# A change to a kernel

A Trainium2 kernel in raw Bass. Each change is traced through the code before it is run; then its result is given, and at the end why.

## The inputs

From the reference program:

~~~python
D_MODEL = 1024
BATCH = 1
SEQ = 512
DEPTH = 2
CHUNK = 64
N_A_LAYERS = DEPTH // 2
N_B_LAYERS = DEPTH - N_A_LAYERS
MLA_HEADS = 8
Q_LORA = 384
KV_LORA = 256
NOPE_DIM = 128
ROPE_DIM = 64
V_DIM = 128
ROPE_THETA = 10000.0
Q_BLOCK = 128
B_HEADS = 16
B_HEAD_DIM = 64
LEFT_CHUNKS = 8
BAND = (LEFT_CHUNKS + 1) * CHUNK
MAX_REL = 256
REL_TABLE = MAX_REL + CHUNK
D_FF = -(-8 * D_MODEL // (3 * 256)) * 256
EPS = 1e-6
DEPTH_2 = 1
N_HEADS = 8
HEAD_DIM = 64
N_KV_GROUPS = 2
HEADS_PER_GROUP = N_HEADS // N_KV_GROUPS
ATTN_WIDTH = N_HEADS * HEAD_DIM
KV_WIDTH = N_KV_GROUPS * HEAD_DIM
CMP_BLOCK = 32
CMP_STRIDE = 16
CMP_HIDDEN = 128
SEL_BLOCK = 64
SEL_TOP = 16
WINDOW = 512
Q_CHUNK = 64
FORCE_BONUS = 1.0e4
NEG_INF = -1.0e30
CONV_CH = 512
CONV_WIDTH = 31
FFN_DIM = 2816
FFN_CONV_WIDTH = 3
NORM_EPS = 1e-6
IN_SIZES = (ATTN_WIDTH, KV_WIDTH, KV_WIDTH, KV_WIDTH, KV_WIDTH, KV_WIDTH, KV_WIDTH,
            3 * N_HEADS, 2 * CONV_CH, 2 * D_MODEL)
N_IN = sum(IN_SIZES)
def setup_inputs(seed=0):
    out = dict(first_inputs(seed))
    for name, value in second_inputs(seed + 1).items():
        if name != "x":
            out[name + "_2"] = value
    return out
def setup_inputs(seed=0):
    import zlib
    import numpy as np
    out = dict(_drawn_inputs(seed))
    spreads = {}
    factors = {'norm1_g_2': 4.783,
     'cmp_pe_k_2': 8.0,
     'cmp_pe_v_2': 7.585,
     'cmp_k_w1_2': 5.377,
     'cmp_k_w2_2': 5.47,
     'conv_dw_b_2': 8.0,
     'conv_ln_g_2': 5.845,
     'conv_ln_b_2': 22.098,
     'norm2_g_2': 2.827,
     'ffn_dw_b_2': 7.447}
    for name, (base, spread) in spreads.items():
        noise = np.random.default_rng([zlib.crc32(name.encode()), seed]).standard_normal(out[name].shape)
        drawn = base * np.exp(spread * noise) if base else spread * noise
        out[name] = __import__('jax').numpy.asarray(drawn.astype(out[name].dtype))
    for name, factor in factors.items():
        out[name] = (out[name] * factor).astype(out[name].dtype)
    return out
~~~

## The kernel

This version passes the check below. Parts that the changes do not touch are left out, as marked.

~~~python
import numpy as np
import concourse.bass as bass
from concourse import mybir
from concourse.alu_op_type import AluOpType as ALU
F32 = mybir.dt.float32
F32R = mybir.dt.float32r
I32 = mybir.dt.int32
ACT = mybir.ActivationFunctionType
AX = mybir.AxisListType
P = 128
T = 512
D = 1024
KD = D // P
FF = 2816
KF = FF // P
QL, KVL = 384, 256
HEADS_A, NOPE, ROPE = 8, 128, 64
PAIRS_B = 8
PAIRS_C = 4
QT = T // P
# ... lines 21 to 27 left out
HUGE = 3.0e38
# ... lines 29 to 31 left out
    at = 0
# ... lines 33 to 44 left out
        for half in range(2):
# ... lines 46 to 93 left out
        for half in range(2):
# ... lines 95 to 109 left out
    at, where = 0, {}
# ... lines 111 to 122 left out
def shape_constants():
    c = np.zeros((P, N_CONST), np.float32)
    def put(name, a):
        at, n = CONST_AT[name]
# ... lines 127 to 140 left out
    half = ROPE // 2
# ... lines 142 to 145 left out
class Signal:
    def __init__(self, nc, name, unit=1):
        self.sem, self.unit, self.value, self.after, self.known = nc.alloc_semaphore(name), unit, 0, {}, False
    def done(self, *keys):
        self.value += self.unit
        for key in keys:
            self.after[key] = self.value
        return self.sem, self.unit
    def at(self, key):
        return self.sem, self.after[key] if self.known else 1
# ... lines 156 to 158 left out
    def wait_ge(self, sem, value):
        return self
    def then_inc(self, sem, value):
        return self
# ... lines 163 to 166 left out
def build(nc, x_in, pos_in, stream, gains_in, consts_in, rel_in, w1_in, out):
    n_units = weight_units(None)[0]
    KB = 1024
    def sb(name, shape, offset, dt=F32):
        return nc.alloc_sbuf_tensor_at(name, shape, dt, offset=offset)
    X = 16512
    HH, HL = X + 16 * KB, X + 32 * KB
    WR = X + 48 * KB
    Y = WR + 24 * KB
    R = Y + 16 * KB
    C = R + 88 * KB
    x = sb("x", [P, KD, T], X)
    hh = sb("hh", [P, KD, T], HH, F32R)
    hl = sb("hl", [P, KD, T], HL, F32R)
    raw = [sb(f"raw{j}", [P, 1024], WR + 4 * KB * j) for j in range(2)]
    whi = [sb(f"whi{j}", [P, 1024], WR + 8 * KB + 4 * KB * j, F32R) for j in range(2)]
    wlo = [sb(f"wlo{j}", [P, 1024], WR + 16 * KB + 4 * KB * j, F32R) for j in range(2)]
# ... lines 184 to 203 left out
    h2h = sb("h2h", [P, KD, T], R2, F32R)
    h2l = sb("h2l", [P, KD, T], R2 + 16 * KB, F32R)
    R3 = R2 + 32 * KB
    qB = [sb(f"qB{b}", [P, T], R3 + 2 * KB * b) for b in range(2)]
    kB = [sb(f"kB{b}", [P, T], R3 + 4 * KB + 2 * KB * b) for b in range(2)]
    vB = [sb(f"vB{b}", [P, QT, P], R3 + 8 * KB + 2 * KB * b) for b in range(2)]
# ... lines 210 to 224 left out
    tmp = [sb(f"tmp{j}", [P, T], C + 2 * KB * j) for j in range(8)]
    rs = [sb(f"rs{j}", [P, T], C + 16 * KB + 2 * KB * ((j + 2) % 3)) for j in range(3)]
    C2 = C + 22 * KB
    n_fixed = CONST_AT["maskA"][0]
    cst = sb("cst", [P, n_fixed], C2)
# ... lines 230 to 233 left out
    stat = sb("stat", [P, 64], C3)
# ... lines 235 to 243 left out
    bank = [nc.alloc_psum_tensor(f"bank{j}", [P, T], F32) for j in range(8)]
    def cc(name, a=0, n=None):
        o, w = CONST_AT[name]
        return cst[:, o + a:o + a + (w if n is None else n)]
    def gg(name, k=0, n=1):
        return gn[:, GAIN_AT[name][0] + k:GAIN_AT[name][0] + k + n]
    ident, ones = cc("ident"), cc("ones")
# ... lines 251 to 257 left out
    out_put = Signal(nc, "out_stored", 16)
    w_hi, w_lo = Signal(nc, "weight_high"), Signal(nc, "weight_low")
    proj, summed = Signal(nc, "projected"), Signal(nc, "summed")
    scored, turned, mixed = Signal(nc, "scored"), Signal(nc, "transposed"), Signal(nc, "mixed")
    high, squared, expd = Signal(nc, "high_part"), Signal(nc, "squared"), Signal(nc, "exponent")
    spread, made = Signal(nc, "transposed_copied"), Signal(nc, "function_applied")
    evicted, low, stats = Signal(nc, "evicted"), Signal(nc, "low_part"), Signal(nc, "statistic")
    normed, joined, formed = Signal(nc, "normalised"), Signal(nc, "joined"), Signal(nc, "vector_formed")
    every = raw_in + x_got + bias_got + w1_got + [
# ... lines 267 to 272 stand in the diff
            e.dma_start(raw[u % 2][:, :], stream[u, :, :]).then_inc(*raw_in[u % 2].done(u))
    def round_unit(e):
        u = turn["act"]
        turn["act"] += 1
# ... lines 277 to 289 stand in the diff
        turn["pe"] += 1
# ... lines 291 to 297 stand in the diff
    def project(e, bk, hb, lb, key, ks=KD):
        u = next_unit(e)
        for k in range(ks):
            mm = product(e, u, k, bank[bk][:, :], hb[:, k, :], lb[:, k, :], k == 0, k == ks - 1)
        mm.then_inc(*proj.done(key, ("unit", u)))
    SPOT = {0: (0, 0), 2: (0, 128), 1: (1, 0), 3: (2, 0)}
    ORDER = (0, 2, 1, 3)
    PO = {0: 0, 1: 128, 2: 384, 3: 768}
    GROUPS = ((0, (0, 2)), (1, (1,)), (2, (3,)))
    def W(t):
        return (t + 1) * P
    def pe_scores(e, g, n, pieces):
        b, tiles = GROUPS[g]
        for t in tiles:
            for i, (qf, kf) in enumerate(pieces):
# ... lines 313 to 315 left out
    def dve_min(e, n, t, pb, st, bias, scale):
        b, c = SPOT[t]
        e.tensor_tensor_reduce(out=pb[:, PO[t]:PO[t] + W(t)], in0=bank[b][:, c:c + W(t)], in1=bias[:, T - W(t):T],
                               scale=-scale, scalar=HUGE, op0=ALU.add, op1=ALU.min,
                               accum_out=stat[:, st + t:st + t + 1]).then_inc(*stats.done((n, "min", t)))
# ... lines 321 to 328 left out
    def act_exp(e, n, pb, st):
        for t in ORDER:
            r = pb[:, PO[t]:PO[t] + W(t)]
            e.wait_ge(*stats.at((n, "min", t)))
            e.activation(r, r, ACT.Exp, scale=-1.0, bias=stat[:, st + t:st + t + 1],
                         accum_out=stat[:, st + 4 + t:st + 5 + t]).then_inc(*expd.done((n, t)))
    def dve_normalise(e, n, pb, st, gate=None):
        r = stat[:, st + 8:st + 12]
        e.wait_ge(*expd.at((n, ORDER[-1])))
        e.reciprocal(r, stat[:, st + 4:st + 8]).then_inc(*stats.done((n, "inv")))
        e.wait_ge(*stats.at((n, "inv")))
        if gate is not None:
            e.tensor_tensor(r, r, gate, ALU.mult).then_inc(*stats.done((n, "gated")))
            e.wait_ge(*stats.at((n, "gated")))
# ... lines 343 to 365 left out
    def pe_times_v(e, n, vf, r0, r1, first=True, last=True):
# ... lines 367 to 371 left out
    def pe_token_major(e, n, src, banks=(5, 6)):
# ... lines 373 to 384 left out
    def dve_scale(e, bk, r, dst, key):
        e.tensor_tensor(dst, bank[bk][:, :], r[:, :], ALU.mult).then_inc(*evicted.done(key))
    def act_square(e, dst, src, key):
        e.activation(dst[:, :], src, ACT.Square).then_inc(*squared.done(key))
    def pe_sum(e, bk, src, first, last, key):
        e.matmul(bank[bk][:, :], ones, src, start=first, stop=last).then_inc(*summed.done(key))
    def dve_mean(e, r, bk, n, key):
        e.wait_ge(*summed.at(key))
        e.tensor_scalar(r[:, :], bank[bk][:, :], 1.0 / n, EPS, ALU.mult, ALU.add).then_inc(*stats.done((key, "mean")))
    def act_root(e, r, key):
        e.wait_ge(*stats.at((key, "mean")))
        e.activation(r[:, :], r[:, :], ACT.Sqrt).then_inc(*made.done((key, "root")))
    def dve_inverse(e, r, key):
        e.wait_ge(*made.at((key, "root")))
        e.reciprocal(r[:, :], r[:, :]).then_inc(*stats.done((key, "inv")))
    def dve_low(e, lo, src, gain, hi, key):
        e.wait_ge(*high.at(key))
        e.scalar_tensor_tensor(lo, src, gain, hi.bitcast(F32), ALU.mult, ALU.subtract).then_inc(*low.done(key))
# ... lines 403 to 416 left out
            op = e.tensor_scalar(ang[:, :], ang[:, :], cc("inv"), None, ALU.mult)
        elif n in (2, 9):
            op = e.tensor_scalar(kk_[:, :], ang[:, :], float(1.0 / TWO_PI), 0.0 if n == 2 else 0.25, ALU.mult, ALU.add)
        elif n in (3, 10):
            op = e.tensor_scalar(kk_[:, :], kk_[:, :], MAGIC, None, ALU.add)
        elif n in (4, 11):
            op = e.tensor_scalar(kk_[:, :], kk_[:, :], -MAGIC, None, ALU.add)
        elif n in (5, 12):
            op = e.scalar_tensor_tensor(rr[:, :], kk_[:, :], -c1, ang[:, :], ALU.mult, ALU.add)
        elif n in (6, 13):
            op = e.scalar_tensor_tensor(rr[:, :], kk_[:, :], -c2, rr[:, :], ALU.mult, ALU.add)
        elif n in (7, 14):
# ... lines 429 to 701 left out
    def mla_dve(e):
# ... lines 703 to 706 left out
        dve_mean(e, rs[2], 7, KVL, ("a", 4))
        dve_inverse(e, rs[2], ("a", 4))
        e.wait_ge(*stats.at((("a", 4), "inv")))
# ... lines 710 to 712 left out
        for p in range(NA):
# ... lines 714 to 716 left out
                mla_unit_dve(e, 0, p + 1)
            mla_probs_dve(e, p, 1)
            dve_normalise(e, ("A", p, 1), probsA[1], 16)
            if more:
                mla_unit_dve(e, 1, p + 1)
            mla_out_dve(e, p, 0)
            if more:
                mla_unit_dve(e, 2, p + 1)
                mla_probs_dve(e, p + 1, 0)
# ... lines 726 to 732 stand in the diff
            e.wait_ge(*formed.at((key, "sq", m - 1)))
        e.tensor_tensor(tmp[7][:, :], tmp[7][:, :], tmp[m % 2][:, :], ALU.add).then_inc(*formed.done((key, "sq", m)))
    def square_tile(e, key, m, src):
        if m >= 3:
# ... lines 737 to 756 stand in the diff
        e.wait_ge(*summed.at((key, "tokens")))
        e.activation(stat[:, 12:16], bank[7][:, 0:QT], ACT.Sqrt, scale=1.0 / D, bias=cc("eps"))\
            .then_inc(*made.done((key, "root")))
# ... lines 760 to 768 stand in the diff
            if m >= 2:
                e.wait_ge(*evicted.at((key, m - 2)))
            project(e, m % 2, oh, ol, (key, m))
# ... lines 772 to 782 stand in the diff
            e.tensor_copy(y[:, m, :], bank[m % 2][:, :]).then_inc(*evicted.done((key, m)))
# ... lines 784 to 832 stand in the diff
                if (half, kk) == (0, 0):
                    e.wait_ge(*low.at((key, KF - 2)))
                if (half, kk) == (0, KF // 2 - 1):
                    e.wait_ge(*low.at((key, KF - 1)))
                end = kk == KF // 2 - 1
                for r, m in ([(r, m) for m in range(4) for r in range(2)] if end
                             else [(r, m) for r in range(2) for m in (2, 3, 0, 1)]):
                    if kk == 0 and r == 0 and half == 0 and m < 2:
                        e.wait_ge(*evicted.at((key, ("gate", "up")[m], KF - 1)))
                    mm = product(e, u, 4 * r + m, bank[4 * half + m][:, :], fh[:, 2 * kk + r, :], fl[:, 2 * kk + r, :],
                                 kk == 0 and r == 0, end and r == 1)
                    if end and r == 1:
                        mm.then_inc(*(proj.done((key, "down", 4 * half + m), ("unit", u)) if m == 3
                                      else proj.done((key, "down", 4 * half + m))))
                if not end:
                    mm.then_inc(*proj.done(("unit", u)))
        e.wait_ge(*evicted.at((key, "down", 5)))
# ... lines 850 to 859 stand in the diff
                        e.wait_ge(*(low.at((key, j - 1)) if r else formed.at((key, "product", j - 1))))
                    e.activation(tmp[4 + r][:, :], tmp[2 + r][:, :], ACT.Identity, scale=gg("fdw", (r * KF + j) * 3 + 2),
# ... lines 862 to 874 stand in the diff
                    e.wait_ge(*evicted.at((key, "down", mi)))
# ... lines 876 to 881 stand in the diff
            for r, part in enumerate(("gate", "up")):
                e.wait_ge(*proj.at((key, part, j)))
                if j and not conv:
                    e.wait_ge(*(low.at((key, j - 1)) if r else formed.at((key, "product", j - 1))))
                if j and conv:
                    e.wait_ge(*formed.at((key, part, j - 1)))
                dve_scale(e, b0 + r, rs[0], tmp[2 + r][:, :], (key, part, j))
                if conv:
                    u, acc = tmp[2 + r], tmp[4 + r]
                    e.wait_ge(*made.at((key, part, j)))
                    e.scalar_tensor_tensor(acc[:, 1:T], u[:, 0:T - 1], gg("fdw", (r * KF + j) * 3 + 1), acc[:, 1:T],
                                           ALU.mult, ALU.add).then_inc(*formed.done((key, part, j, 1)))
                    e.wait_ge(*formed.at((key, part, j, 1)))
                    e.scalar_tensor_tensor(acc[:, 2:T], u[:, 0:T - 2], gg("fdw", (r * KF + j) * 3), acc[:, 2:T],
                                           ALU.mult, ALU.add).then_inc(*formed.done((key, part, j)))
            g, u = (tmp[4], tmp[5]) if conv else (tmp[2], tmp[3])
            e.wait_ge(*made.at((key, "silu", j)))
            if conv:
                e.wait_ge(*formed.at((key, "up", j)))
            else:
                e.wait_ge(*evicted.at((key, "up", j)))
            e.tensor_tensor(u[:, :], u[:, :], g[:, :], ALU.mult).then_inc(*formed.done((key, "product", j)))
            e.wait_ge(*formed.at((key, "product", j)))
            e.tensor_scalar(fh[:, j, :], u[:, :], 1.0, None, ALU.mult).then_inc(*formed.done((key, "high", j)))
            e.wait_ge(*formed.at((key, "high", j)))
            e.tensor_tensor(fl[:, j, :], u[:, :], fh[:, j, :].bitcast(F32), ALU.subtract).then_inc(*low.done((key, j)))
        for half in range(2):
            for m in range(4):
                mi = 4 * half + m
                e.wait_ge(*proj.at((key, "down", mi)))
                if conv:
                    e.tensor_tensor(x[:, mi, :], bank[mi][:, :], x[:, mi, :], ALU.add).then_inc(*evicted.done((key, "down", mi)))
                else:
                    e.tensor_copy(y[:, mi, :], bank[mi][:, :]).then_inc(*evicted.done((key, "down", mi)))
# ... lines 916 to 920 left out
    PAIR_SPOT = {(0, 0): (0, 0), (0, 2): (0, P), (0, 1): (4, 0), (0, 3): (1, 0),
                 (1, 0): (2, 0), (1, 2): (2, P), (1, 1): (6, 0), (1, 3): (3, 0)}
    TURNED = (((0, 0),), ((1, 0), (3, 384)), ((2, 0),))
    TURNED_IN = ((0, 1, 4), (2, 3, 7))
    PT_AT = {0: 0, 1: 512, 3: 896, 2: 1024}
    def pair_scores_pe(e, n, qf, kf):
        for t in ORDER:
            for h in range(2):
                bk, c = PAIR_SPOT[h, t]
# ... lines 930 to 932 left out
    def pair_mins_dve(e, n, h, pb, bias, scale):
        st = 16 * h
        for t in ORDER:
            bk, c = PAIR_SPOT[h, t]
            e.wait_ge(*scored.at((n, h, bk)))
            e.tensor_tensor_reduce(out=pb[:, PO[t]:PO[t] + W(t)], in0=bank[bk][:, c:c + W(t)], in1=bias[:, T - W(t):T],
                                   scale=-scale, scalar=HUGE, op0=ALU.add, op1=ALU.min,
                                   accum_out=stat[:, st + t:st + t + 1]).then_inc(*stats.done(((n, h), "min", t)))
    def pair_transposes_pe(e, n, probs):
        e.wait_ge(*stats.at(((n, 1), "min", ORDER[-1])))
        for h in range(2):
            for i, parts in enumerate(TURNED):
                for k, c in parts:
                    bk = TURNED_IN[h][i]
# ... lines 947 to 951 left out
    def pair_spread_act(e, n, PTs):
        for h in range(2):
            for i, (at, w) in enumerate(((0, 512), (512, 512), (1024, 256))):
                e.wait_ge(*turned.at((n, h, i)))
                e.activation(PTs[h][:, at:at + w], bank[TURNED_IN[h][i]][:, 0:w], ACT.Copy).then_inc(*spread.done((n, h, i)))
    def pair_times_v_pe(e, n, vf, PTs, first=True, last=True):
# ... lines 958 to 964 left out
    def load_bias(e, p, h):
        if p:
            e.wait_ge(*stats.at(((("B", p - 1), h), "min", 3)))
        elif h == 0:
            e.wait_ge(*bias_put.at(0))
        e.dma_start(biasB[h][:, :], bias_dram[2 * p + h, :, :]).then_inc(*bias_got[h].done(p))
    def b_values_pe(e, p):
        e.wait_ge(*evicted.at(("vB", p)))
        for t in range(QT):
            mm = e.transpose(bank[5][:, t * P:(t + 1) * P], vtmpB[:, t * P:(t + 1) * P], ident)
        mm.then_inc(*turned.done(("vB", p)))
    def b_values_act(e, p):
        e.wait_ge(*turned.at(("vB", p)))
        e.activation(vB[p % 2][:, :, :], bank[5][:, :].rearrange("p (k c) -> p k c", c=P), ACT.Copy).then_inc(*spread.done(("vB", p)))
    def b_mins_dve(e, p, h):
        e.wait_ge(*bias_got[h].at(p))
        corner = biasB[h][0:CHUNK, T - CHUNK:T]
        e.tensor_scalar(corner, corner, 0.0, MASKED, ALU.mult, ALU.add).then_inc(*formed.done(("B", p, h, "mask")))
        e.wait_ge(*formed.at(("B", p, h, "mask")))
        if p:
# ... lines 985 to 1027 stand in the diff
                project(e, 6, hh, hl, ("kB", p + 1))
                b_values_pe(e, p + 1)
            if p:
                e.wait_ge(*low.at(("B", p - 1)))
            pair_transposes_pe(e, ("B", p), probsB)
            if more:
                e.wait_ge(*spread.at(("vB", p + 1)))
                project(e, 5, h2h, h2l, ("qB", p + 1))
            pair_times_v_pe(e, ("B", p), lambda k, h: vB[p % 2][:, k, 64 * h:64 * h + 64], PTB)
    def b_act(e):
        b_first_act(e)
        for p in range(PAIRS_B):
            more = p + 1 < PAIRS_B
            for h in range(2):
                if p:
                    e.wait_ge(*stats.at((((("B", p - 1), h)), "inv")))
                act_exp(e, (("B", p), h), probsB[h], 16 * h)
# ... lines 1045 to 1049 left out
            if p:
                e.wait_ge(*mixed.at(("B", p - 1)))
# ... lines 1052 to 1055 left out
    def b_dve(e):
        b_first_dve(e)
        for p in range(PAIRS_B):
            more, nb = p + 1 < PAIRS_B, (p + 1) % 2
            b_mins_dve(e, p, 0)
            b_mins_dve(e, p, 1)
            if more:
                e.wait_ge(*proj.at(("vB", p + 1)))
                if p == 0:
                    e.wait_ge(*turned.at(("vB", 0)))
                dve_scale(e, 5, rs[0], vtmpB[:, :], ("vB", p + 1))
            dve_normalise(e, (("B", p), 0), probsB[0], 0)
            dve_normalise(e, (("B", p), 1), probsB[1], 16)
            if more:
                e.wait_ge(*proj.at(("kB", p + 1)))
                dve_scale(e, 6, rs[0], kB[nb][:, :], ("kB", p + 1))
                e.wait_ge(*proj.at(("qB", p + 1)))
                dve_scale(e, 5, rs[0], qB[nb][:, :], ("qB", p + 1))
            e.wait_ge(*mixed.at(("B", p)))
            e.tensor_scalar(oh[:, p, :], bank[7][:, :], 1.0, None, ALU.mult).then_inc(*formed.done(("B", p, "high")))
# ... lines 1076 to 1090 stand in the diff
        e.wait_ge(*evicted.at("g"))
        for t in range(QT):
            mm = e.transpose(bank[5][:, t * P:(t + 1) * P], tmp[7][:, t * P:(t + 1) * P], ident)
        mm.then_inc(*turned.done("g"))
        for s in range(2):
            e.wait_ge(*evicted.at((("za", "zg")[s], 3)))
            project(e, s, hh, hl, ("cmp", s))
        e.wait_ge(*formed.at(("conv", 3)))
        for c in range(4):
            pe_sum(e, 7, zc[:, c, :], c == 0, c == 3, ("zc", c))
        compress_pe(e, 0)
        for c in range(4):
            e.wait_ge(*squared.at(("zc", c)))
            pe_sum(e, 7, tmp[c % 2][:, :], c == 0, c == 3, ("zc2", c))
        compress_pe(e, 1)
        for br in range(2):
            e.wait_ge(*evicted.at(("kd", 0, 1) if br else ("cmp", 0)))
            project(e, 0, hh, hl, ("kd", br))
            e.wait_ge(*evicted.at(("vC", 0) if br else ("cmp", 1)))
            project(e, 1, hh, hl, ("vC", br))
            pe_token_major(e, ("vC", br), tmp[6])
        project(e, 3, hh, hl, ("qC", 0))
        e.wait_ge(*made.at(("hid", 1)))
# ... lines 1114 to 1116 left out
        for g in range(2):
            for h in range(2):
                mm = e.matmul(bank[2][32 * h:32 * h + N_CMP, 64 * g:64 * g + 64],
                              hid[1][:, g * N_CMP:(g + 1) * N_CMP], gg("w2v", 0, 64), start=True, stop=True)
        mm.then_inc(*mixed.done("vc"))
    def compress_pe(e, s):
        name = ("pek", "pev")[s]
        e.wait_ge(*made.at(("kp", s, 3)))
        e.wait_ge(*w1_got[s].at(0))
        if s:
            e.wait_ge(*made.at(("hid", 0)))
# ... lines 1128 to 1130 left out
        for n in range(16):
            mm = e.matmul(bank[2][:, 64:65], w1[s][:, n, :], gg(name, n), start=n == 0, stop=n == 15)
        mm.then_inc(*mixed.done(("cmp", s)))
    def compress_act(e, s):
        e.wait_ge(*evicted.at(("pe", s)))
        e.activation(hid[s][:, 0:2 * N_CMP], bank[2][:, 0:2 * N_CMP], ACT.Gelu_apprx_tanh, bias=stat[:, 60 + s:61 + s])\
            .then_inc(*made.done(("hid", s)))
    def compress_dve(e, s):
        e.wait_ge(*mixed.at(("cmp", s)))
# ... lines 1140 to 1151 stand in the diff
                round_unit(e)
                gate_act(e, 3 * c + j)
        e.wait_ge(*turned.at("g"))
        e.activation(gtok[:, :, :], bank[5][:, :].rearrange("p (k c) -> p k c", c=P)[:, :, 0:24], ACT.Sigmoid)\
            .then_inc(*made.done("gtok"))
        for s in range(2):
            round_unit(e)
            e.wait_ge(*evicted.at(("cmp", s)))
            if s == 0:
                e.wait_ge(*formed.at(("conv", 3)))
            for g in range(2):
                r = slice(64 * g, 64 * g + 64)
                e.activation(kp[s][0:64, g, :], tmp[5 + s][r, :], ACT.Copy).then_inc(*made.done(("kp", s, 2 * g)))
                e.activation(kp[s][64:128, g, 0:T - 1], tmp[5 + s][r, 1:T], ACT.Copy).then_inc(*made.done(("kp", s, 2 * g + 1)))
        compress_act(e, 0)
        for c in range(4):
            e.wait_ge(*formed.at(("centred", c)))
            if c >= 2:
                e.wait_ge(*summed.at(("zc2", c - 2)))
            act_square(e, tmp[c % 2], zc[:, c, :], ("zc", c))
# ... lines 1172 to 1175 left out
        for c in range(4):
            tb = 2 + c % 2
            e.wait_ge(*formed.at(("unit", c)))
            if c >= 2:
                e.wait_ge(*low.at(("z", c - 2)))
            e.activation(tmp[tb][:, :], zc[:, c, :], ACT.Silu, scale=gg("lng", c), bias=gg("lnb", c))\
                .then_inc(*made.done(("z", c)))
            e.wait_ge(*made.at(("z", c)))
            e.activation(oh[:, 4 + c, :], tmp[tb][:, :], ACT.Copy).then_inc(*high.done(("z", c)))
        round_unit(e)
    def branch_act(e, br):
        round_unit(e)
        e.wait_ge(*evicted.at(("kd", br, 0)))
        e.activation(kd[br][0][64:128, :], kd[br][0][0:64, :], ACT.Copy).then_inc(*made.done(("kd", br, 0)))
        e.wait_ge(*evicted.at(("kd", br, 1)))
        e.activation(kd[br][1][0:64, :], kd[br][1][64:128, :], ACT.Copy).then_inc(*made.done(("kd", br, 1)))
# ... lines 1192 to 1206 left out
        e.tensor_tensor(gsig[:, i, :], bank[bk][:, :], rs[0][:, :], ALU.mult).then_inc(*evicted.done(("gate", i)))
# ... lines 1208 to 1253 left out
            e.tensor_tensor(zc[:, c, :], zc[:, c, :], rs[2][:, :], ALU.mult).then_inc(*formed.done(("unit", c)))
# ... lines 1255 to 1302 left out
    def c_normalise_dve(e, n):
# ... lines 1304 to 1306 left out
        gate = gtok[:, :, 3 * h + 1 + br:3 * h + 2 + br].rearrange("p t a -> p (t a)")
# ... lines 1308 to 1322 left out
    def compressed_front_dve(e, p):
# ... lines 1324 to 1345 left out
        gate = gtok[:, :, 6 * p:6 * p + 6].rearrange("p t (e b) -> p t e b", b=3)[:, :, :, 0]
# ... lines 1347 to 1414 left out
    def c_act(e):
        c_first_act(e)
        for n in range(-2, NC_):
            p = n // 4
            if n >= 1:
                e.wait_ge(*mixed.at(("C", n - 1)))
# ... lines 1421 to 1432 left out
            elif n % 4 == 3:
                round_unit(e)
                gate_act(e, 12 + p)
                e.wait_ge(*mixed.at(("C", n)))
                e.activation(oh[:, p, :], bank[7][:, :], ACT.Copy).then_inc(*high.done(("C", p)))
    def c_dve(e):
        c_first_dve(e)
        for n in range(-2, NC_):
# ... lines 1441 to 1447 left out
            elif n + 1 < NC_:
                c_normalise_dve(e, n + 1)
            if n < 0:
                continue
            if n % 4 == 1 and p + 1 < PAIRS_C:
                e.wait_ge(*proj.at(("qC", p + 1)))
                if p:
                    e.wait_ge(*scored.at((("C", 4 * p - 1), 2)))
                dve_scale(e, 3 + (p + 1) % 2, rs[0], qC[(p + 1) % 2][:, :], ("qC", p + 1))
            elif n % 4 == 3:
# ... lines 1458 to 1463 stand in the diff
            u = next_unit(e)
            if m == 0:
                e.wait_ge(*low.at(("C", 3)))
            if m >= 2:
                e.wait_ge(*evicted.at(("conv_br", m - 2)))
            for k in range(4):
                mm = product(e, u, 4 + k, bank[bb][:, :], oh[:, 4 + k, :], ol[:, 4 + k, :], k == 0, k == 3)
            mm.then_inc(*proj.done(("conv_br", m)))
            for k in range(4):
                mm = product(e, u, k, bank[ba][:, :], oh[:, k, :], ol[:, k, :], k == 0, k == 3)
            mm.then_inc(*proj.done(("attn_br", m), ("unit", u)))
        for m in range(KD):
            u = next_unit(e)
# ... lines 1477 to 1509 stand in the diff
            e.wait_ge(*proj.at(("attn_br", m)))
            if m == 0:
                e.wait_ge(*made.at(("gate", 15)))
            e.tensor_tensor(tmp[ta][:, :], bank[ba][:, :], gsig[:, m, :], ALU.mult).then_inc(*evicted.done(("attn_br", m)))
            e.tensor_tensor(tmp[tb][:, :], bank[bb][:, :], gsig[:, 8 + m, :], ALU.mult).then_inc(*evicted.done(("conv_br", m)))
# ... lines 1515 to 1532 stand in the diff
        for k in range(KD):
            e.scalar_tensor_tensor(y[:, k, :], x[:, k, :], gg("final", k), bank[7][:, :], ALU.mult, ALU.mult)\
                .then_inc(*joined.done(("out", k)))
    def final_act(e):
        for k in range(KD):
            e.wait_ge(*joined.at(("out", k)))
            e.dma_start(out_v[:, k, :], y[:, k, :]).then_inc(*out_put.done(k))
        e.wait_ge(*out_put.at(KD - 1))
    def sync_program(e):
        x_v = x_in.rearrange("(k p) t -> p k t", p=P)
        e.dma_start(x[:, 0:4, :], x_v[:, 0:4, :]).then_inc(*x_got[0].done(0))
        e.dma_start(raw[0][:, :], stream[0, :, :]).then_inc(*raw_in[0].done(0))
        e.dma_start(x[:, 4:8, :], x_v[:, 4:8, :]).then_inc(*x_got[1].done(0))
        e.dma_start(raw[1][:, :], stream[1, :, :]).then_inc(*raw_in[1].done(1))
        load_units(e)
    def gpsimd_program(e):
        low_units(e)
    def tensor_program(e):
# ... lines 1551 to 1561 stand in the diff
        ffn_pe(e, "F2", True)
    def scalar_program(e):
        latents_act(e)
        mla_act(e)
        out_act(e, "oA")
        join_act(e, "j0", "fpre0")
        ffn_act(e, "F0", False)
        b_act(e)
        out_act(e, "oB")
        join_act(e, "j2", "fpre1")
        ffn_act(e, "F1", False)
        c_act(e)
        merge_act(e)
        ffn_act(e, "F2", True)
# ... lines 1576 to 1602 left out
    with block:
        @block.sync
        def _(e):
            sync_program(e)
        @block.gpsimd
        def _(e):
            gpsimd_program(e)
        @block.tensor
        def _(e):
            tensor_program(e)
        @block.scalar
        def _(e):
            scalar_program(e)
        @block.vector
        def _(e):
            vector_program(e)
def kernel(**inputs):
# ... lines 1620 to 1654 left out
    args = [nc.dram_tensor(n, v.shape, mybir.dt.from_np(v.dtype), kind="ExternalInput").ap() for n, v in arrays.items()]
    args.append(nc.dram_tensor("out", (D, T), F32, kind="ExternalOutput").ap())
# ... lines 1657 to 1659 left out
~~~

## The check

Each version is built for the chip and then run in the instruction-level simulator with its race detector on. The run must end, and the outputs must be finite and agree with the reference within bounds. A version can fail by a data race, a semaphore race, a deadlock, NaN or inf, wrong values, a read of memory that it has not written, or a refusal by the build. The simulator fills memory that was never written with NaN and refuses most reads of bytes that still belong to an earlier tile. The race detector takes semaphore waits and drains, with what follows from them, as order. Queue order serves between TensorE's matmuls and transposes, except in the row-tile case below; on another engine it does not order a compute instruction's write after an earlier compute instruction's read, whatever the distance. It also counts as data races, when nothing orders them, two engines on one PSUM bank and 32-partition quadrant, reads included; two matmuls from different row tiles of one tiling mode into one bank and quadrant; and two Pool instructions in which different Q7 cores both read or both write the same 16 partitions, the cores being counted from each operand's start partition. A wait on an engine's compute instruction covers its earlier compute instructions. Most reads of SBUF or PSUM bytes last written under another tensor's name are refused, padding included.

## Change 1, to the kernel above

~~~diff
--- before.py
+++ after.py
@@ -267,6 +267,29 @@
         gains_got, consts_got, pos_got, mask_got, rel_got, rel_put, bias_put, out_put, w_hi, w_lo, proj, summed, scored,
         turned, mixed, high, squared, expd, spread, made, evicted, low, stats, normed, joined, formed]
     turn = {}
+    FIRST = {"F0": 26, "B": 92, "F1": 124, "C": 190, "F2": 241}
+    OWN_AT = {"F0": R + 72 * KB, "B": R, "F1": R + 48 * KB, "C": R, "F2": R + 48 * KB}
+    slot, before = [], []
+    last_in = [None, None]
+    for u in range(n_units):
+        own = [n for n in FIRST if u - FIRST[n] in (0, 1)]
+        if own:
+            at = OWN_AT[own[0]] + 8 * KB * (u - FIRST[own[0]])
+            slot.append((sb(f"own_hi{u}", [P, 1024], at, F32R), sb(f"own_lo{u}", [P, 1024], at + 4 * KB, F32R)))
+            before.append(None)
+        else:
+            j = 0 if last_in[0] is None or (last_in[1] is not None and last_in[0] < last_in[1]) else 1
+            slot.append((whi[j], wlo[j]))
+            before.append(last_in[j])
+            last_in[j] = u
+    def own_slot_free(e, u):
+        if u - FIRST["B"] in (0, 1) or u - FIRST["C"] in (0, 1):
+            b = FIRST["B"] if u < FIRST["C"] else FIRST["C"]
+            e.wait_ge(*proj.at(("unit", b - 11 + 1 + 2 * (u - b))))
+        elif u == FIRST["F1"]:
+            e.wait_ge(*proj.at(("qB", PAIRS_B - 1)))
+        elif u == FIRST["F2"]:
+            e.wait_ge(*evicted.at(("conv_br", KD - 1)))
     def load_units(e):
         for u in range(2, n_units):
             e.wait_ge(*w_lo.at(u - 2))
@@ -277,13 +300,14 @@
         if u >= n_units:
             return
         e.wait_ge(*raw_in[u % 2].at(u))
-        if u >= 2:
-            e.wait_ge(*proj.at(("unit", u - 2)))
-        e.activation(whi[u % 2][:, :], raw[u % 2][:, :], ACT.Copy).then_inc(*w_hi.done(u))
+        if before[u] is not None:
+            e.wait_ge(*proj.at(("unit", before[u])))
+        own_slot_free(e, u)
+        e.activation(slot[u][0][:, :], raw[u % 2][:, :], ACT.Copy).then_inc(*w_hi.done(u))
     def low_units(e):
         for u in range(n_units):
             e.wait_ge(*w_hi.at(u))
-            e.tensor_tensor(wlo[u % 2][:, :], raw[u % 2][:, :], whi[u % 2][:, :].bitcast(F32), ALU.subtract)\
+            e.tensor_tensor(slot[u][1][:, :], raw[u % 2][:, :], slot[u][0][:, :].bitcast(F32), ALU.subtract)\
                 .then_inc(*w_lo.done(u))
     def next_unit(e):
         u = turn["pe"]
@@ -291,7 +315,7 @@
         e.wait_ge(*w_lo.at(u))
         return u
     def product(e, u, blk, o, h, l, first, last):
-        wh, wl = (w[u % 2][:, blk * P:(blk + 1) * P] for w in (whi, wlo))
+        wh, wl = (w[:, blk * P:(blk + 1) * P] for w in slot[u])
         e.matmul(o, wh, h, start=first, stop=False)
         e.matmul(o, wh, l, start=False, stop=False)
         return e.matmul(o, wl, h, start=False, stop=last)
@@ -726,7 +750,18 @@
             mla_out_dve(e, p, 1)
     def fill_clock(e, n):
         for _ in range(n):
-            e.matmul(bank[5][:, :], ones, cst[:, 0:T], start=True, stop=True)
+            e.matmul(bank[5][:, 0:P], ones, ident, start=True, stop=True)
+    def token_sums_pe(e, bk, src, first, last):
+        for t in range(QT):
+            mm = e.matmul(bank[bk][:, t:t + 1], src[:, t * P:(t + 1) * P], ones[:, 0:1], start=first and t == 0,
+                          stop=last and t == QT - 1, skip_group_check=True)
+        return mm
+    def spread_tokens_pe(e, bk, key, col):
+        e.wait_ge(*stats.at((key, "tokens")))
+        for t in range(QT):
+            mm = e.matmul(bank[bk][:, t * P:(t + 1) * P], stat[:, col + t:col + t + 1].to_broadcast([P, P]), ident,
+                          start=True, stop=True)
+        mm.then_inc(*summed.done((key, "inverse")))
     def add_square(e, key, m):
         e.wait_ge(*squared.at((key, m)))
         if m > 1:
@@ -737,20 +772,14 @@
             e.wait_ge(*formed.at((key, "sq", m - 2)))
         act_square(e, tmp[m % 2] if m else tmp[7], src, (key, m))
     def token_root_pe(e, key):
+        e.wait_ge(*formed.at((key, "sq", KD - 2)))
+        token_sums_pe(e, 7, tmp[7], True, False)
         fill_clock(e, 2)
-        e.wait_ge(*formed.at((key, "sq", KD - 2)))
-        for t in range(QT):
-            e.matmul(bank[7][:, t:t + 1], tmp[7][:, t * P:(t + 1) * P], ones[:, 0:1], start=t == 0, stop=False,
-                     skip_group_check=True)
         e.wait_ge(*squared.at((key, KD - 1)))
-        for t in range(QT):
-            mm = e.matmul(bank[7][:, t:t + 1], tmp[(KD - 1) % 2][:, t * P:(t + 1) * P], ones[:, 0:1], start=False,
-                          stop=t == QT - 1, skip_group_check=True)
-        mm.then_inc(*summed.done((key, "tokens")))
-        fill_clock(e, 2)
-        e.wait_ge(*formed.at((key, "diagonal")))
-        e.matmul(bank[7][:, :], ones, tmp[7][:, :], start=True, stop=True).then_inc(*summed.done((key, "inverse")))
-        fill_clock(e, 2)
+        token_sums_pe(e, 7, tmp[(KD - 1) % 2], False, True).then_inc(*summed.done((key, "tokens")))
+        fill_clock(e, 3)
+        spread_tokens_pe(e, 7, key, 12)
+        fill_clock(e, 12)
     def token_root_act(e, key, src):
         e.activation(stat[:, 28:29], cc("eps"), ACT.Sqrt).then_inc(*made.done((key, "table")))
         square_tile(e, key, KD - 1, src)
@@ -760,9 +789,6 @@
     def token_root_dve(e, key):
         e.wait_ge(*made.at((key, "root")))
         e.reciprocal(stat[:, 12:16], stat[:, 12:16]).then_inc(*stats.done((key, "tokens")))
-        e.wait_ge(*stats.at((key, "tokens")))
-        e.tensor_tensor(tmp[7][:, :].rearrange("p (t c) -> p t c", t=QT), ident.unsqueeze(1).to_broadcast([P, QT, P]),
-                        stat[:, 12:16].unsqueeze(2).to_broadcast([P, QT, P]), ALU.mult).then_inc(*formed.done((key, "diagonal")))
     def out_pe(e, key):
         e.wait_ge(*low.at(("A", NA - 1, 1) if key == "oA" else ("B", PAIRS_B - 1)))
         for m in range(KD):
@@ -772,11 +798,16 @@
         token_root_pe(e, key)
     def out_act(e, key):
         for m in range(KD):
-            round_unit(e)
-            e.wait_ge(*evicted.at((key, m)))
+            if m == KD - 2:
+                round_unit(e)
+                round_unit(e)
             if m < KD - 1:
+                round_unit(e)
+                e.wait_ge(*evicted.at((key, m)))
                 square_tile(e, key, m, y[:, m, :])
+        e.wait_ge(*evicted.at((key, KD - 1)))
         token_root_act(e, key, y[:, KD - 1, :])
+        round_unit(e)
     def out_dve(e, key):
         for m in range(KD):
             e.wait_ge(*proj.at((key, m)))
@@ -784,49 +815,69 @@
             if m >= 2:
                 add_square(e, key, m - 1)
         token_root_dve(e, key)
-    def join_pe(e, key, bk, out_key):
-        u = next_unit(e)
+    def join_pe(e, key, outs, added=False):
+        us = [next_unit(e) for _ in outs]
         for k in range(KD):
-            e.wait_ge(*low.at((key, k)))
-            mm = product(e, u, k, bank[bk][:, :], hh[:, k, :], hl[:, k, :], k == 0, k == KD - 1)
-            if k == KD - 1:
-                mm.then_inc(*proj.done(out_key, ("unit", u)))
-            e.wait_ge(*squared.at((key, k)))
-            pe_sum(e, 6, tmp[k % 2][:, :], k == 0, k == KD - 1, (key, k))
-    def join_act(e, key, gain):
+            for i, (u, (bk, out_key, second)) in enumerate(zip(us, outs)):
+                e.wait_ge(*low.at((key, "second", k) if second else (key, k)))
+                h, l = (h2h, h2l) if second else (hh, hl)
+                mm = product(e, u, k, bank[bk][:, :], h[:, k, :], l[:, k, :], k == 0, k == KD - 1)
+                if k == KD - 1:
+                    mm.then_inc(*proj.done(out_key, ("unit", u)))
+            if not added:
+                e.wait_ge(*squared.at((key, k)))
+                token_sums_pe(e, 6, tmp[k % 2], k == 0, k == KD - 1).then_inc(*summed.done((key, k)))
+        if added:
+            e.wait_ge(*formed.at((key, "sq", KD - 1)))
+            token_sums_pe(e, 6, tmp[7], True, True).then_inc(*summed.done((key, KD - 1)))
+    def join_root_pe(e, key):
+        spread_tokens_pe(e, 6, key, 16)
+    def join_act(e, key, gain, second=None):
         for k in range(KD):
             e.wait_ge(*joined.at((key, k)))
             e.activation(hh[:, k, :], x[:, k, :], ACT.Copy, scale=gg(gain, k)).then_inc(*high.done((key, k)))
             if k >= 2:
                 e.wait_ge(*summed.at((key, k - 2)))
             act_square(e, tmp[k % 2], x[:, k, :], (key, k))
-        act_root(e, rs[0], (key, KD - 1))
+            if second:
+                e.activation(h2h[:, k, :], x[:, k, :], ACT.Copy, scale=gg(second, k)).then_inc(*high.done((key, "second", k)))
+        e.wait_ge(*summed.at((key, KD - 1)))
+        e.activation(stat[:, 16:20], bank[6][:, 0:QT], ACT.Sqrt, scale=1.0 / D, bias=cc("eps"))\
+            .then_inc(*made.done((key, "root")))
+        e.wait_ge(*summed.at((key, "inverse")))
+        e.activation(rs[0][:, :], bank[6][:, :], ACT.Copy).then_inc(*made.done((key, "inv")))
     def join_tile(e, key, post, k):
         tb = 2 + k % 4
         e.tensor_tensor(tmp[tb][:, :], y[:, k, :], bank[7][:, :], ALU.mult).then_inc(*formed.done((key, "scaled", k)))
         e.wait_ge(*formed.at((key, "scaled", k)))
         e.scalar_tensor_tensor(x[:, k, :], tmp[tb][:, :], gg(post, k), x[:, k, :], ALU.mult, ALU.add)\
             .then_inc(*joined.done((key, k)))
-    def join_dve(e, key, before, post, gain):
+    def join_dve(e, key, before, post, gain, second=None):
         e.wait_ge(*summed.at((before, "inverse")))
         join_tile(e, key, post, 0)
         for k in range(KD):
             if k + 1 < KD:
                 join_tile(e, key, post, k + 1)
             dve_low(e, hl[:, k, :], x[:, k, :], gg(gain, k), hh[:, k, :], (key, k))
-        dve_mean(e, rs[0], 6, D, (key, KD - 1))
-        dve_inverse(e, rs[0], (key, KD - 1))
-        e.wait_ge(*stats.at(((key, KD - 1), "inv")))
+            if second:
+                dve_low(e, h2l[:, k, :], x[:, k, :], gg(second, k), h2h[:, k, :], (key, "second", k))
+        join_root_dve(e, key)
+    def join_root_dve(e, key):
+        e.wait_ge(*made.at((key, "root")))
+        e.reciprocal(stat[:, 16:20], stat[:, 16:20]).then_inc(*stats.done((key, "tokens")))
+        e.wait_ge(*made.at((key, "inv")))
     def ffn_pe(e, key, conv):
         for j in range(KF):
             b0 = 2 if j == 0 else 0
+            if j == 0:
+                continue
             if j >= 2:
                 e.wait_ge(*evicted.at((key, "gate", j - 1)))
-            if j:
                 project(e, b0, hh, hl, (key, "gate", j))
-            if j >= 2:
                 e.wait_ge(*evicted.at((key, "up", j - 1)))
             project(e, b0 + 1, hh, hl, (key, "up", j))
+            if j == 1:
+                join_root_pe(e, {"F0": "j0", "F1": "j2", "F2": "x2"}[key])
         for half in range(2):
             for kk in range(KF // 2):
                 u = next_unit(e)
@@ -850,10 +901,11 @@
         token_root_pe(e, (key, "down"))
     def ffn_act(e, key, conv):
         for j in range(KF):
-            round_unit(e)
+            if j:
+                round_unit(e)
             if conv:
                 for r, part in enumerate(("gate", "up")):
-                    if r:
+                    if r and j:
                         round_unit(e)
                     e.wait_ge(*evicted.at((key, part, j)))
                     if j:
@@ -862,13 +914,17 @@
                                  bias=gg("fdwb", r * KF + j)).then_inc(*made.done((key, part, j)))
                 e.wait_ge(*formed.at((key, "gate", j)))
             else:
-                round_unit(e)
+                if j:
+                    round_unit(e)
                 e.wait_ge(*evicted.at((key, "gate", j)))
             g = tmp[4 if conv else 2]
             e.activation(g[:, :], g[:, :], ACT.Silu).then_inc(*made.done((key, "silu", j)))
         for half in range(2):
-            for kk in range(KF // 2):
+            for kk in range(KF // 2 - half):
                 round_unit(e)
+                if half and kk == 8:
+                    round_unit(e)
+                    round_unit(e)
             for m in range(4):
                 mi = 4 * half + m
                 if mi < KD - 1:
@@ -876,6 +932,7 @@
                     square_tile(e, (key, "down"), mi, (x if conv else y)[:, mi, :])
         e.wait_ge(*evicted.at((key, "down", KD - 1)))
         token_root_act(e, (key, "down"), (x if conv else y)[:, KD - 1, :])
+        round_unit(e)
     def ffn_dve(e, key, conv):
         for j in range(KF):
             b0 = 2 if j == 0 else 0
@@ -985,43 +1042,28 @@
             e.wait_ge(*turned.at((("B", p - 1), h, 2)))
         pair_mins_dve(e, ("B", p), h, probsB[h], biasB[h], SCALE_B)
     def b_first_pe(e):
-        join_pe(e, "j1", 5, ("vB", 0))
-        project(e, 0, hh, hl, ("kB", 0))
-        u = next_unit(e)
-        for k in range(KD):
-            e.wait_ge(*low.at(("pre1", k)))
-            mm = product(e, u, k, bank[1][:, :], h2h[:, k, :], h2l[:, k, :], k == 0, k == KD - 1)
-        mm.then_inc(*proj.done(("qB", 0), ("unit", u)))
-        b_values_pe(e, 0)
+        join_pe(e, "j1", ((5, ("vB", 0), False), (0, ("kB", 0), False), (1, ("qB", 0), True)))
+        join_root_pe(e, "j1")
     def b_first_act(e):
-        join_act(e, "j1", "kvsrc")
-        round_unit(e)
-        e.wait_ge(*stats.at((("j1", KD - 1), "inv")))
+        join_act(e, "j1", "kvsrc", "pre1")
         load_bias(e, 0, 0)
         load_bias(e, 0, 1)
         round_unit(e)
-        for k in range(KD):
-            e.activation(h2h[:, k, :], x[:, k, :], ACT.Copy, scale=gg("pre1", k)).then_inc(*high.done(("pre1", k)))
-        round_unit(e)
         b_values_act(e, 0)
     def b_first_dve(e):
-        join_dve(e, "j1", ("F0", "down"), "fpost0", "kvsrc")
-        e.wait_ge(*proj.at(("vB", 0)))
+        join_dve(e, "j1", ("F0", "down"), "fpost0", "kvsrc", "pre1")
+        dve_scale(e, 1, rs[0], qB[0][:, :], ("qB", 0))
+        dve_scale(e, 0, rs[0], kB[0][:, :], ("kB", 0))
         dve_scale(e, 5, rs[0], vtmpB[:, :], ("vB", 0))
-        e.wait_ge(*proj.at(("kB", 0)))
-        dve_scale(e, 0, rs[0], kB[0][:, :], ("kB", 0))
-        for k in range(KD):
-            dve_low(e, h2l[:, k, :], x[:, k, :], gg("pre1", k), h2h[:, k, :], ("pre1", k))
-        e.wait_ge(*proj.at(("qB", 0)))
-        dve_scale(e, 1, rs[0], qB[0][:, :], ("qB", 0))
     def b_pe(e):
         b_first_pe(e)
         for p in range(PAIRS_B):
             more = p + 1 < PAIRS_B
-            e.wait_ge(*evicted.at(("qB", p)))
+            e.wait_ge(*evicted.at(("qB", p) if p else ("kB", 0)))
             pair_scores_pe(e, ("B", p), qB[p % 2], kB[p % 2])
             if more:
                 if p == 0:
+                    b_values_pe(e, 0)
                     e.wait_ge(*spread.at(("vB", 0)))
                 project(e, 5, hh, hl, ("vB", p + 1))
                 e.wait_ge(*stats.at(((("B", p), 1), "min", 1)))
@@ -1076,15 +1118,16 @@
             e.wait_ge(*formed.at(("B", p, "high")))
             e.tensor_tensor(ol[:, p, :], bank[7][:, :], oh[:, p, :].bitcast(F32), ALU.subtract).then_inc(*low.done(("B", p)))
     def c_first_pe(e):
-        join_pe(e, "j3", 4, "g")
+        join_pe(e, "j3", ((4, "g", False), (0, ("za", 0), False), (1, ("zg", 0), False)))
         for c in range(4):
             if c:
                 e.wait_ge(*evicted.at(("za", c - 1)))
-            project(e, 0, hh, hl, ("za", c))
-            if c:
+                project(e, 0, hh, hl, ("za", c))
                 e.wait_ge(*evicted.at(("zg", c - 1)))
-            project(e, 1, hh, hl, ("zg", c))
+                project(e, 1, hh, hl, ("zg", c))
             for j in range(3):
+                if (c, j) == (0, 1):
+                    join_root_pe(e, "j3")
                 if (c, j) > (0, 1):
                     e.wait_ge(*evicted.at(("gate", 3 * c + j - 2 if j == 2 else 3 * c + j - (1 if j == 0 else 3))))
                 project(e, 2 + j % 2, hh, hl, ("gate", 3 * c + j))
@@ -1140,12 +1183,13 @@
         e.tensor_copy(stat[:, 60 + s:61 + s], bank[2][:, 64:65]).then_inc(*evicted.done(("pe", s)))
     def c_first_act(e):
         join_act(e, "j3", "norm1")
-        round_unit(e)
+        e.wait_ge(*proj.at(("unit", FIRST["C"] + 1)))
         for s in range(2):
             e.dma_start(w1[s][:, :, :], w1_in[s]).then_inc(*w1_got[s].done(0))
         for c in range(4):
             round_unit(e)
-            round_unit(e)
+            if c:
+                round_unit(e)
             e.wait_ge(*evicted.at(("zg", c)))
             e.activation(tmp[3][:, :], tmp[3][:, :], ACT.Sigmoid).then_inc(*made.done(("zg", c)))
             for j in range(3):
@@ -1458,6 +1502,8 @@
                 gate_dve(e, 12 + p, 3)
                 e.wait_ge(*high.at(("C", p)))
                 e.tensor_tensor(ol[:, p, :], bank[7][:, :], oh[:, p, :].bitcast(F32), ALU.subtract).then_inc(*low.done(("C", p)))
+    mh = sb("merged_hi", [P, KD, T], Y, F32R)
+    ml = sb("merged_lo", [P, KD, T], R + 64 * KB, F32R)
     def merge_pe(e):
         for m in range(KD):
             ba, bb = 2 * (m % 2), 2 * (m % 2) + 1
@@ -1477,33 +1523,33 @@
             if m < 2:
                 e.wait_ge(*evicted.at(("conv_br", 6)))
             else:
-                e.wait_ge(*evicted.at(("x", m - 2)))
+                e.wait_ge(*joined.at(("x2", m - 2)))
             for k in range(KD):
                 if m == 0:
                     e.wait_ge(*low.at(("merge", k)))
-                mm = product(e, u, k, bank[m % 2][:, :], hh[:, k, :], hl[:, k, :], k == 0, k == KD - 1)
+                mm = product(e, u, k, bank[m % 2][:, :], mh[:, k, :], ml[:, k, :], k == 0, k == KD - 1)
             mm.then_inc(*proj.done(("x", m), ("unit", u)))
-        e.wait_ge(*formed.at(("x2", "sq", KD - 1)))
-        pe_sum(e, 6, tmp[7][:, :], True, True, "x2")
-        u = next_unit(e)
-        for k in range(KD):
-            e.wait_ge(*low.at(("norm2", k)))
-            mm = product(e, u, k, bank[2][:, :], hh[:, k, :], hl[:, k, :], k == 0, k == KD - 1)
-        mm.then_inc(*proj.done(("F2", "gate", 0), ("unit", u)))
+        e.wait_ge(*joined.at(("x2", KD - 2)))
+        join_pe(e, "x2", ((2, ("F2", "gate", 0), False), (3, ("F2", "up", 0), False), (0, ("F2", "gate", 1), False)), True)
     def merge_act(e):
         for m in range(KD):
             round_unit(e)
             e.wait_ge(*formed.at(("merge", m)))
-            e.activation(hh[:, m, :], tmp[2 + m % 2][:, :], ACT.Copy).then_inc(*high.done(("merge", m)))
+            e.activation(mh[:, m, :], tmp[2 + m % 2][:, :], ACT.Copy).then_inc(*high.done(("merge", m)))
+        e.activation(stat[:, 28:29], cc("eps"), ACT.Sqrt).then_inc(*made.done(("x2", "table")))
         for m in range(KD):
+            if m == KD - 2:
+                round_unit(e)
+                round_unit(e)
             round_unit(e)
-            e.wait_ge(*evicted.at(("x", m)))
+            e.wait_ge(*joined.at(("x2", m)))
+            e.activation(hh[:, m, :], x[:, m, :], ACT.Copy, scale=gg("norm2", m)).then_inc(*high.done(("x2", m)))
             square_tile(e, "x2", m, x[:, m, :])
-        for k in range(KD):
-            if k == 0:
-                e.wait_ge(*proj.at(("x", KD - 1)))
-            e.activation(hh[:, k, :], x[:, k, :], ACT.Copy, scale=gg("norm2", k)).then_inc(*high.done(("norm2", k)))
-        act_root(e, rs[0], "x2")
+        e.wait_ge(*summed.at(("x2", KD - 1)))
+        e.activation(stat[:, 16:20], bank[6][:, 0:QT], ACT.Sqrt, scale=1.0 / D, bias=cc("eps"))\
+            .then_inc(*made.done(("x2", "root")))
+        e.wait_ge(*summed.at(("x2", "inverse")))
+        e.activation(rs[0][:, :], bank[6][:, :], ACT.Copy).then_inc(*made.done(("x2", "inv")))
     def merge_dve(e):
         for m in range(KD):
             ba, bb, ta, tb = 2 * (m % 2), 2 * (m % 2) + 1, 2 + m % 2, 4 + m % 2
@@ -1515,18 +1561,15 @@
             e.wait_ge(*evicted.at(("conv_br", m)))
             e.tensor_tensor(tmp[ta][:, :], tmp[ta][:, :], tmp[tb][:, :], ALU.add).then_inc(*formed.done(("merge", m)))
             e.wait_ge(*high.at(("merge", m)))
-            e.tensor_tensor(hl[:, m, :], tmp[ta][:, :], hh[:, m, :].bitcast(F32), ALU.subtract).then_inc(*low.done(("merge", m)))
+            e.tensor_tensor(ml[:, m, :], tmp[ta][:, :], mh[:, m, :].bitcast(F32), ALU.subtract).then_inc(*low.done(("merge", m)))
         for m in range(KD):
             e.wait_ge(*proj.at(("x", m)))
-            e.tensor_tensor(x[:, m, :], bank[m % 2][:, :], x[:, m, :], ALU.add).then_inc(*evicted.done(("x", m)))
+            e.tensor_tensor(x[:, m, :], bank[m % 2][:, :], x[:, m, :], ALU.add).then_inc(*joined.done(("x2", m)))
+            dve_low(e, hl[:, m, :], x[:, m, :], gg("norm2", m), hh[:, m, :], ("x2", m))
             if m >= 2:
                 add_square(e, "x2", m - 1)
         add_square(e, "x2", KD - 1)
-        for k in range(KD):
-            dve_low(e, hl[:, k, :], x[:, k, :], gg("norm2", k), hh[:, k, :], ("norm2", k))
-        dve_mean(e, rs[0], 6, D, "x2")
-        dve_inverse(e, rs[0], "x2")
-        e.wait_ge(*stats.at(("x2", "inv")))
+        join_root_dve(e, "x2")
     out_v = out.rearrange("(k p) t -> p k t", p=P)
     def final_dve(e):
         e.wait_ge(*summed.at((("F2", "down"), "inverse")))
@@ -1551,11 +1594,11 @@
         latents_pe(e)
         mla_pe(e)
         out_pe(e, "oA")
-        join_pe(e, "j0", 2, ("F0", "gate", 0))
+        join_pe(e, "j0", ((2, ("F0", "gate", 0), False), (3, ("F0", "up", 0), False), (0, ("F0", "gate", 1), False)))
         ffn_pe(e, "F0", False)
         b_pe(e)
         out_pe(e, "oB")
-        join_pe(e, "j2", 2, ("F1", "gate", 0))
+        join_pe(e, "j2", ((2, ("F1", "gate", 0), False), (3, ("F1", "up", 0), False), (0, ("F1", "gate", 1), False)))
         ffn_pe(e, "F1", False)
         c_pe(e)
         merge_pe(e)
~~~

### Trace

Step 1. Inventory, in diff order.
- Prologue: adds `FIRST`, `OWN_AT`, `slot`, `before`, `own_slot_free`. Ten units get private slots inside R.
- `round_unit`, `low_units`, `product`: use `slot[u]` and `before[u]`.
- `fill_clock`: 128 columns of bank 5. New `token_sums_pe`, `spread_tokens_pe`.
- `token_root_*`: the diagonal product on `tmp[7]` is gone; bank 7 is filled from broadcast `stat` columns 12-15.
- `out_act`: rounds moved.
- `join_*`: up to three units at once; token sums in bank 6 columns 0-3; `stat[:, 16:20]`; `rs[0]` copied by ACT.
- `ffn_*`: gate 0, up 0, gate 1 move into the join; root after up 1; rounds moved.
- B: vB, kB, qB joined; h2h/h2l made in the join; `b_values_pe(e, 0)` moved after the first scores.
- C: g, za 0, zg 0 joined; w1 DMA waits on unit 191.
- Merge: new `mh` at Y, `ml` at R+64 KiB; hh/hl of norm2 made in the x loop; `joined` replaces `evicted` for x.

Step 2. Do the `FIRST` constants match the stream? F0 starts at 26. A feed-forward takes 44+22 = 66 units: 26+66 = 92. B takes 24 and oB 8: 124. F1: 190. C takes 1+8+16+2+2+2+4 = 35 and merge 16: 241. All agree. The consumption order also holds: joins take (gate 0, up 0, gate 1), (vB, kB, qB), (g, za 0, zg 0), the sequence in which the old code drew them.

Step 3. Slot rotation. Units 0 and 1 take slots 0 and 1, and unit 2 returns to slot 0 with `before` = 0. At 26 and 27 the rotation pauses; 28 takes 24's slot and 29 takes 25's. `raw[u % 2]` keeps parity, and its reload waits on `w_lo.at(u - 2)`, whose Pool subtraction itself waited on the ACT rounding. Closed by `before[u]`.

Step 4. Is every unit rounded before PE blocks on it? With the old lookahead of two, `out_act` for oA begins at unit 20. Trips 0-5 round 20-25; trip 6 rounds 26, 27, 28; after the root, 29. `join_pe` needs 26-28, and up 1 needs 29 before `join_root_pe`. Present. `ffn_act` j=1..21 rounds 30-71; half 0 rounds 72-82; half 1 kk=0..7 rounds 83-90, kk=8 rounds 91, 92, 93, kk=9 rounds 94, and the tail 95. B then rounds 96, as the old three rounds reached. F1 ends at 193, and C at c=0 rounds 194; gate 0 (unit 193) precedes the root at (0,1). No starvation.

Step 5. Can an early round wait on work that needs ACT itself? Round 28 waits for unit 24, oA m=6, which needs `evicted` 4; DVE's earlier square sums need only squares 0-5, already issued. Round 94 waits for unit 90, half 1 kk=9, which needs nothing more from ACT. Merge is tighter: rounds 227-234 in its first loop, 235-240 at x trips 0-5, 241-243 at trip 6, 244 at trip 7. Round 243 waits for unit 239 (x m=6), which needs `joined` ("x2", 4). DVE's low 4 needs high 4, already done. Round 244 needs x m=7, hence `joined` 5. No cycle.

Step 6. Do own slots overwrite live bytes? The offset arithmetic fits fh at R with 2 KiB per tile; the declarations are left out. Unit 92 waits on unit 81+1 = 82, half 1 kk=1, the last reader of fh[0..3], 8 KiB. Unit 93 waits on 84, the last reader of fh[4..7]. C gives 180 and 182 likewise. For F1, R2 = R+32 KiB would put h2l at R+48..64, and 124 waits on `proj.at(("qB", PAIRS_B - 1))`; the defining line for R2 is left out. F0 at R+72 has no extra wait, but its round follows `evicted` ("oA", 5), after PE's part-A reads; other part-A users are unseen. Later fl writes wait on PE projections issued after the own reads. w1's DMA waits on unit 191, which also covers 190.

Step 7. Bank 6 during a join. At k=0, t=0 has `start`; it clears the bank's bits on all four quadrants, so t=1..3 find clear bits and overwrite, and k=1..7 accumulate. This is the first_mm-on-the-first-only idiom with disjoint columns of the Trainium skill's PSUM page. ACT's root reads after `summed` (KD-1). The spread waits on `stats` tokens, after DVE's reciprocal, after ACT's `made` root, so bank 6 is not overwritten under the reader. The values: lhsT broadcasts stat[p] over 128 columns and ident moves, giving stat[j] in every row, the row that `ones` times the diagonal gave.

Step 8. Is the ACT write of `rs[0]` ordered after older DVE reads? It waits on `summed` inverse, PE on `stats` tokens, on DVE after those reads. DVE resumes only at `made` inv. PE next writes bank 6 in B scores, after `evicted` kB, after that wait. In F0 and F1 bank 6 returns in down half 1. PE's read of `stat` 16-19 precedes B's new minima, by the same `made` wait.

Step 9. B start. The three `proj` waits vanish. PE issued all three groups before the spread, and matmuls complete in program order by the tensor engine page, so `made` inv covers banks 5, 0, 1. Evictions go qB, kB, vB; PE waits on kB, which covers qB. Scores use banks 0, 4, 1, 2, 6, 3, not 5. `b_values_pe` then waits on vB. ACT blocks on `turned` vB 0, but scores and transposes need only DVE, whose bias DMA ACT issued earlier. Unit 95 is ready for vB 1. In the join loop, ACT at k waits on `summed` k-2, whose h2h high part is already issued. No deadlock.

Step 10. Token root and banks. `token_sums_pe` on bank 7 waits on `formed` sq 6. In the out phases bank 7 holds no projection. In the down phases down 7's eviction is assumed before that sum; the square-sum lines are left out, though the old code waited on the same event. Fill matmuls use bank 5 after `evicted` down 5. Next, ACT's sqrt read precedes the spread through `stats` tokens.

Step 11. Merge operands. mh writes follow `formed` merge m, which follows PE's attn_br; PE reads after `low` merge k. hh/hl in the x loop are overwritten after x m's product, hence after all C projections. `dve_low` reads x just written by DVE, and `e.wait_ge(*high.at(key))` follows ACT's wait on `joined`. Bank 0 is reused for gate 1 after `joined` 6; bank 1 for up 1 after low 7, hence after `joined` 7. Banks 2 and 3 were evicted before any x. y is rewritten by `final_dve` before its DMA, so no mh bytes are read as y. Whether ml at R+64 KiB touches gsig cannot be read; F2's slot at R+48 waiting on conv_br 7 fits gsig ending at R+64.

Step 12. Weighing. No printed line yields a fault. The riskiest access is the early write of units 92/93 into fh, closed by `e.wait_ge(*proj.at(("unit", b - 11 + 1 + 2 * (u - b))))`; the residue is the unseen layout under `ml` and the F0 slots. The forecast is a pass.

Verdict before the run: it passes the check (chance of passing: 80 in 100).

### Result

The version passed the check. It also gave the right result on a Trainium2 chip.

## Why change 1 passed

A near version deadlocked:

~~~text
DeadlockException: Deadlock detected!
simulate(): machine quiescent with 28 timeline(s) still parked — deadlock:
  core 0 I-1267: parked on SemWait { wait: SyncWait { sync_type: semaphore, id: 116, ant_name: Some("weight_high"), wait_mode: sem_ge_imm, wait_value: Some(239), wait_reg: None }, receive_overhead_ns: 35 }
  core 0 I-13335: parked on SemWait { wait: SyncWait { sync_type: semaphore, id: 119, ant_name: Some("summed"), wait_mode: sem_ge_imm, wait_value: Some(66), wait_reg: None }, receive_overhead_ns: 8 }
[cut]
~~~

From that version to this one (the hunks that bear on the fault; one other is left out):

~~~diff
--- before.py
+++ after.py
@@ -816,5 +816,5 @@
                 add_square(e, key, m - 1)
         token_root_dve(e, key)
-    def join_pe(e, key, outs):
+    def join_pe(e, key, outs, added=False):
         us = [next_unit(e) for _ in outs]
         for k in range(KD):
@@ -825,6 +825,10 @@
                 if k == KD - 1:
                     mm.then_inc(*proj.done(out_key, ("unit", u)))
-            e.wait_ge(*squared.at((key, k)))
-            token_sums_pe(e, 6, tmp[k % 2], k == 0, k == KD - 1).then_inc(*summed.done((key, k)))
+            if not added:
+                e.wait_ge(*squared.at((key, k)))
+                token_sums_pe(e, 6, tmp[k % 2], k == 0, k == KD - 1).then_inc(*summed.done((key, k)))
+        if added:
+            e.wait_ge(*formed.at((key, "sq", KD - 1)))
+            token_sums_pe(e, 6, tmp[7], True, True).then_inc(*summed.done((key, KD - 1)))
     def join_root_pe(e, key):
         spread_tokens_pe(e, 6, key, 16)
@@ -1527,5 +1530,6 @@
                 mm = product(e, u, k, bank[m % 2][:, :], mh[:, k, :], ml[:, k, :], k == 0, k == KD - 1)
             mm.then_inc(*proj.done(("x", m), ("unit", u)))
-        join_pe(e, "x2", ((2, ("F2", "gate", 0), False), (3, ("F2", "up", 0), False), (0, ("F2", "gate", 1), False)))
+        e.wait_ge(*joined.at(("x2", KD - 2)))
+        join_pe(e, "x2", ((2, ("F2", "gate", 0), False), (3, ("F2", "up", 0), False), (0, ("F2", "gate", 1), False)), True)
     def merge_act(e):
         for m in range(KD):
@@ -1541,7 +1545,5 @@
             e.wait_ge(*joined.at(("x2", m)))
             e.activation(hh[:, m, :], x[:, m, :], ACT.Copy, scale=gg("norm2", m)).then_inc(*high.done(("x2", m)))
-            if m >= 2:
-                e.wait_ge(*summed.at(("x2", m - 2)))
-            act_square(e, tmp[m % 2], x[:, m, :], ("x2", m))
+            square_tile(e, "x2", m, x[:, m, :])
         e.wait_ge(*summed.at(("x2", KD - 1)))
         e.activation(stat[:, 16:20], bank[6][:, 0:QT], ACT.Sqrt, scale=1.0 / D, bias=cc("eps"))\
@@ -1565,4 +1567,7 @@
             e.tensor_tensor(x[:, m, :], bank[m % 2][:, :], x[:, m, :], ALU.add).then_inc(*joined.done(("x2", m)))
             dve_low(e, hl[:, m, :], x[:, m, :], gg("norm2", m), hh[:, m, :], ("x2", m))
+            if m >= 2:
+                add_square(e, "x2", m - 1)
+        add_square(e, "x2", KD - 1)
         join_root_dve(e, "x2")
     out_v = out.rearrange("(k p) t -> p k t", p=P)
~~~

The weakest place is `merge_act`'s second loop, where ACT both squares x and rounds the units that PE still needs.

The near version waited there on `summed.at(("x2", m - 2))` from m = 2. PE posts that sum only inside `join_pe`, after all eight x projections (units 233 to 240) and after `us = [next_unit(e) for _ in outs]`. ACT had rounded 235, 236 and 237 by trip 2 and then stopped.

The message fits: `weight_high` at 239 is the 239th rounding, unit 238 (x m = 5), awaited in `low_units`. The `summed` wait at 66 is likely ACT's; the message names neither engine nor key, and the other timelines are cut. So PE needs unit 238, Pool needs its high part, ACT needs PE's sum.

The passing version breaks the ring with `square_tile(e, "x2", m, x[:, m, :])`. For m >= 3 it waits on `formed` sq m-2, which DVE posts in trip m-1 through `add_square`, needing from ACT only squares, high parts and weight roundings it has already issued. PE sums `tmp[7]` once, under `added`. The rule, that queues must not wait in a ring, comes from the code and the message.

`e.wait_ge(*joined.at(("x2", KD - 2)))` orders bank 0's reuse; no run shows that line's absence alone.

The trace in hindsight. No step's conclusion is false. Step 1 misstates one detail: it lists gate 0 among the products that move into the join, but for F0 and F1 the old `join_pe` already made gate 0, and only up 0 and gate 1 move. Step 5 came nearest: it recounted merge's rounds (227-234, 235-240, 241-243, 244) and showed that rounds 243 and 244 need only `joined` 4 and 5. It did not test `square_tile`'s own wait on `formed` sq m-2, the wait that replaced the deadlocking one, and step 12 ranked the write into fh as riskiest instead. Step 11 did name the `joined` 6 line. Steps 6, 10, 11 and 12 leaned on left-out lines: R2, other part-A users, the order of down 7's eviction, gsig's place. For the simulator the pass settles those doubts; the chip run gave the right result.

To carry over. When a change moves work to a later place on one queue, list what the waiting engine must still issue before that place is reached, here the weight roundings of ACT behind a sum that PE posts only after all its projections.
